# Broadcasting the first norm weight on the TensorEngine from a one-row load, with new staging tensors in the start-up SBUF overlay

A Trainium2 kernel in raw Bass, reviewed for correctness before it was run.

## The reference

~~~python
import jax, jax.numpy as jnp
from jax import lax
import numpy as np
D_MODEL = 1024
BATCH = 1
SEQ = 1024
DEPTH = 1
DEC_BATCH = 1
DEC_SEQ = 64
PAST_LEN = 256
CHUNK = 64
N_META = 16
D_CONV = D_MODEL // 2
CONV_WIDTH = 3
RET_HEADS = 4
RET_HEAD_DIM = 128
D_RET = RET_HEADS * RET_HEAD_DIM
D_MIX = D_CONV + D_RET
D_FF = 4 * D_MODEL
ROPE_BASE = 10000.0
NORM_EPS = 1e-6
GN_EPS = 1e-5
D_IN = 3 * D_CONV + 4 * D_RET
IN_SPLITS = (D_CONV, 2 * D_CONV, 3 * D_CONV, 3 * D_CONV + D_RET, 3 * D_CONV + 2 * D_RET, 3 * D_CONV + 3 * D_RET)
kernel_name = "hymba_shortconv_retnet_stream_step"
def rmsnorm(x, w):
    xf = x.astype(jnp.float32)
    y = xf * lax.rsqrt(jnp.mean(xf * xf, axis=-1, keepdims=True) + NORM_EPS)
    return (y * w.astype(jnp.float32)).astype(x.dtype)
def rotary(x, pos):
    half = RET_HEAD_DIM // 2
    inv_freq = ROPE_BASE ** (-jnp.arange(half, dtype=jnp.float32) / half)
    ang = pos[:, None] * inv_freq[None, :]
    cos = jnp.cos(ang)[None, :, None, :]
    sin = jnp.sin(ang)[None, :, None, :]
    x1, x2 = x[..., :half], x[..., half:]
    return jnp.concatenate([x1 * cos - x2 * sin, x1 * sin + x2 * cos], axis=-1)
def retention_log_gamma():
    return jnp.log(1.0 - 2.0 ** (-5.0 - jnp.arange(RET_HEADS, dtype=jnp.float32)))
def retention_block(q, k, v, s, log_gamma):
    L = q.shape[1]
    idx = jnp.arange(L, dtype=jnp.float32)
    diff = idx[:, None] - idx[None, :]
    decay = jnp.where(diff[None] >= 0,
                      jnp.exp(jnp.maximum(diff, 0.0)[None] * log_gamma[:, None, None]), 0.0)
    scores = jnp.einsum("bihd,bjhd->bhij", q, k) * decay[None]
    inner = jnp.einsum("bhij,bjhe->bihe", scores, v)
    cross_decay = jnp.exp((idx + 1.0)[:, None] * log_gamma[None, :])
    cross = jnp.einsum("bihd,bhde->bihe", q, s) * cross_decay[None, :, :, None]
    k_decay = jnp.exp((L - 1.0 - idx)[:, None] * log_gamma[None, :])
    s_new = jnp.exp(L * log_gamma)[None, :, None, None] * s + jnp.einsum(
        "bjhd,bjhe,jh->bhde", k, v, k_decay)
    return inner + cross, s_new
def retention_seq(q, k, v, s, lead):
    log_gamma = retention_log_gamma()
    outs = []
    if lead > 0:
        o, s = retention_block(q[:, :lead], k[:, :lead], v[:, :lead], s, log_gamma)
        outs.append(o)
        q, k, v = q[:, lead:], k[:, lead:], v[:, lead:]
    bsz, T = q.shape[0], q.shape[1]
    if T <= CHUNK:
        o, s = retention_block(q, k, v, s, log_gamma)
        outs.append(o)
    else:
        nc = T // CHUNK
        def to_chunks(a):
            return a.reshape(bsz, nc, CHUNK, RET_HEADS, RET_HEAD_DIM).transpose(1, 0, 2, 3, 4)
        def step(state, qkv):
            qc, kc, vc = qkv
            oc, state = retention_block(qc, kc, vc, state, log_gamma)
            return state, oc
        s, o = lax.scan(step, s, (to_chunks(q), to_chunks(k), to_chunks(v)))
        outs.append(o.transpose(1, 0, 2, 3, 4).reshape(bsz, T, RET_HEADS, RET_HEAD_DIM))
    o = jnp.concatenate(outs, axis=1) if len(outs) > 1 else outs[0]
    return o, s
def hybrid_layer(h, pos, conv_hist, ret_state, lead,
                 norm_mix_w, w_in, conv_w, ret_gn_w, w_out, norm_ffn_w, w_up, w_down):
    bsz, T, _ = h.shape
    hn = rmsnorm(h, norm_mix_w)
    proj = hn @ w_in
    xt, b_gate, c_gate, q, k, v, g = jnp.split(proj, IN_SPLITS, axis=-1)
    ucat = jnp.concatenate([conv_hist.astype(h.dtype), c_gate * xt], axis=1)
    conv_y = conv_w[0] * ucat[:, :T] + conv_w[1] * ucat[:, 1:T + 1] + conv_w[2] * ucat[:, 2:]
    conv_out = b_gate * conv_y
    new_hist = ucat[:, T:]
    def heads(a):
        return a.astype(jnp.float32).reshape(bsz, T, RET_HEADS, RET_HEAD_DIM)
    qh = rotary(heads(q), pos)
    kh = rotary(heads(k), pos) * (RET_HEAD_DIM ** -0.5)
    vh = heads(v)
    o, new_state = retention_seq(qh, kh, vh, ret_state.astype(jnp.float32), lead)
    mu = jnp.mean(o, axis=-1, keepdims=True)
    var = jnp.mean(jnp.square(o - mu), axis=-1, keepdims=True)
    o = ((o - mu) * lax.rsqrt(var + GN_EPS)).reshape(bsz, T, D_RET) * ret_gn_w.astype(jnp.float32)
    ret_out = (jax.nn.silu(g.astype(jnp.float32)) * o).astype(h.dtype)
    h = h + jnp.concatenate([conv_out, ret_out], axis=-1) @ w_out
    f = jnp.square(jax.nn.relu(rmsnorm(h, norm_ffn_w) @ w_up)) @ w_down
    return h + f, new_hist, new_state.astype(h.dtype)
def setup_inputs(seed: int = 0) -> dict:
    key = jax.random.key(seed)
    ks = jax.random.split(key, 14)
    f32 = jnp.float32
    return {
        "x_prompt": jax.random.normal(ks[0], (BATCH, SEQ, D_MODEL), f32),
        "x_sample": jax.random.normal(ks[1], (DEC_BATCH, DEC_SEQ, D_MODEL), f32),
        "state_conv": jax.random.normal(ks[2], (DEPTH, DEC_BATCH, CONV_WIDTH - 1, D_CONV), f32),
        "state_ret": 0.5 * jax.random.normal(ks[3], (DEPTH, DEC_BATCH, RET_HEADS, RET_HEAD_DIM, RET_HEAD_DIM), f32),
        "meta_tokens": jax.random.normal(ks[4], (N_META, D_MODEL), f32),
        "norm_mix_w": 1.0 + 0.02 * jax.random.normal(ks[5], (DEPTH, D_MODEL), f32),
        "w_in": jax.random.normal(ks[6], (DEPTH, D_MODEL, D_IN), f32) * D_MODEL ** -0.5,
        "conv_w": jax.random.normal(ks[7], (DEPTH, CONV_WIDTH, D_CONV), f32) * CONV_WIDTH ** -0.5,
        "ret_gn_w": 1.0 + 0.02 * jax.random.normal(ks[8], (DEPTH, D_RET), f32),
        "w_out": jax.random.normal(ks[9], (DEPTH, D_MIX, D_MODEL), f32) * D_MIX ** -0.5,
        "norm_ffn_w": 1.0 + 0.02 * jax.random.normal(ks[10], (DEPTH, D_MODEL), f32),
        "w_up": jax.random.normal(ks[11], (DEPTH, D_MODEL, D_FF), f32) * D_MODEL ** -0.5,
        "w_down": jax.random.normal(ks[12], (DEPTH, D_FF, D_MODEL), f32) * D_FF ** -0.5,
        "norm_final_w": 1.0 + 0.02 * jax.random.normal(ks[13], (D_MODEL,), f32),
    }
def reference(x_prompt, x_sample, state_conv, state_ret, meta_tokens, norm_mix_w, w_in, conv_w,
              ret_gn_w, w_out, norm_ffn_w, w_up, w_down, norm_final_w):
    bp = x_prompt.shape[0]
    meta = jnp.broadcast_to(meta_tokens[None].astype(x_prompt.dtype), (bp, N_META, D_MODEL))
    hp = jnp.concatenate([meta, x_prompt], axis=1)
    pos_p = jnp.arange(hp.shape[1], dtype=jnp.float32) - float(N_META)
    hs = x_sample
    pos_s = jnp.arange(x_sample.shape[1], dtype=jnp.float32) + float(PAST_LEN)
    zero_hist = jnp.zeros((bp, CONV_WIDTH - 1, D_CONV), x_prompt.dtype)
    zero_ret = jnp.zeros((bp, RET_HEADS, RET_HEAD_DIM, RET_HEAD_DIM), jnp.float32)
    conv_p, ret_p, conv_s, ret_s = [], [], [], []
    for l in range(DEPTH):
        params = (norm_mix_w[l], w_in[l], conv_w[l], ret_gn_w[l], w_out[l], norm_ffn_w[l], w_up[l], w_down[l])
        hp, cp, rp = hybrid_layer(hp, pos_p, zero_hist, zero_ret, N_META, *params)
        hs, cs, rs = hybrid_layer(hs, pos_s, state_conv[l], state_ret[l], 0, *params)
        conv_p.append(cp)
        ret_p.append(rp)
        conv_s.append(cs)
        ret_s.append(rs)
    y_prompt = rmsnorm(hp[:, N_META:], norm_final_w)
    y_sample = rmsnorm(hs, norm_final_w)
    return (y_prompt, y_sample, jnp.stack(conv_p), jnp.stack(ret_p), jnp.stack(conv_s), jnp.stack(ret_s))
_drawn_inputs = setup_inputs
def setup_inputs(seed=0):
    import zlib
    import numpy as np
    out = dict(_drawn_inputs(seed))
    spreads = {}
    factors = {'ret_gn_w': 21.857, 'norm_ffn_w': 10.561, 'norm_final_w': 20.413, 'state_conv': 5.04}
    for name, (base, spread) in spreads.items():
        noise = np.random.default_rng([zlib.crc32(name.encode()), seed]).standard_normal(out[name].shape)
        drawn = base * np.exp(spread * noise) if base else spread * noise
        out[name] = __import__('jax').numpy.asarray(drawn.astype(out[name].dtype))
    for name, factor in factors.items():
        out[name] = (out[name] * factor).astype(out[name].dtype)
    return out
~~~

## The kernel before

This version passed the check below.

Parts that the change does not touch are left out, as marked.

~~~python
from contextlib import ExitStack
import numpy as np
import concourse.bass as bass
from concourse import mybir
F32 = mybir.dt.float32
F32R = mybir.dt.float32r
ALU = mybir.AluOpType
ACT = mybir.ActivationFunctionType
P = 128
D = 1024
SEQ = 1024
SAMPLE = 64
PAST = 256
META = 16
DC = 512
HEADS = 4
HD = 128
FF = 4 * D
DIN = 3 * DC + 4 * HEADS * HD
EPS = 1e-6
GN_EPS = 1e-5
KT = D // P
TX = META + SEQ + SAMPLE
TY = SEQ + SAMPLE
TP = TY + SAMPLE
TILES = (TY + P - 1) // P
XTILES = (TX + P - 1) // P
BLK = 368
CGX = [(0, 368), (368, 368), (736, 368)]
CGQ = [(16, 352), (368, 368), (736, 368)]
CGY = [(0, 368), (368, 368), (736, 352)]
CONV = [(0, SEQ, META - 2), (SEQ, SAMPLE, META + SEQ)]
UNITS = [("v", 3 * DC + 2 * DC, CGX), ("k", 3 * DC + DC, CGX), ("q", 3 * DC, CGQ),
         ("g", 3 * DC + 3 * DC, CGQ), ("xt", 0, CGX), ("c", 2 * DC, CGX), ("b", DC, CGQ)]
NU = len(UNITS)
HALVES = 2 * NU
STEPS = ["vA", "vB", "vC", "kC", "UC", "kA", "UA", "sC", "sA", "oC", "oA", "kB", "UB", "tC", "tA",
         "sB", "oB", "tB"]
FIRST = {"vA": (2, 0), "vB": (2, 1), "vC": (2, 2), "kC": (2, 3), "UC": (2, 4), "kA": (2, 5), "UA": (3, 0)}
AFTER = {(1, 1): "vA", (1, 2): "vB", (1, 3): "vC", (2, 2): "kC", (2, 3): "UC", (2, 4): "kA",
         (2, 5): "UA", (3, 2): "sC", (3, 3): "sA", (3, 4): "oC", (3, 5): "oA", (4, 0): "kB",
         (4, 1): "UB", (4, 2): "tC", (4, 3): "tA", (4, 4): "sB", (5, 1): "oB", (5, 5): "tB"}
NS = len(STEPS)
AFTER_FIRST = {**{at: s for at, s in AFTER.items() if s not in FIRST}, **{at: s for s, at in FIRST.items()}}
BY_ACT = ["vA", "vB", "vC", "kC", "kA", "kB"]
BY_DVE = [s for s in STEPS if s not in BY_ACT]
ACT_UNITS = ["v", "g", "xt"]
DVE_UNITS = ["k", "q", "c", "b"]
MIX_PARTS = ["tC", "tA", "tB", 0, 1, 2]
KORDER = [4, 5, 6, 7, 0, 1, 2, 3]
GROUPS = 8
FT = FF // GROUPS // P
# ... lines 53 to 74 left out
def build(nc, x_prompt, x_sample, state_conv, state_ret, meta_tokens, norm_mix_w, w_in, conv_w, ret_gn_w,
# ... lines 76 to 78 left out
    with ctx:
# ... lines 80 to 105 left out
        r_norm = region(4096)
        normw = sb("normw", [P, D], r_norm)
        kd = sb("kd", [P, 4, HD], r_norm)
        kdC = sb("kdC", [P, 2, HD], r_norm + 2048)
# ... lines 110 to 113 left out
        mv = sb("mv", [P, 2], region(8))
        gs = sb("gs", [P, 3, 4], region(48))
        small = sb("small", [P, 4, 4], region(64))
        inv_ms = sb("inv_ms", [P, TILES], region(36))
        eps = sb("eps", [P, 1], region(4))
        r3 = place["at"]
        v_tok = sb("v_tok", [P, 10, HD], region(10 * HD * 4))
        u = sb("u", [P, TX + 2], region((TX + 2) * 4))
        y = sb("y", [P, TY], region(TY * 4))
        cos_t = sb("cos_t", [P, TX], region(TX * 4))
        sin_t = sb("sin_t", [P, TX], region(TX * 4))
        qT = sb("qT", [P, TY], region(TY * 4))
        kT = sb("kT", [P, TX], region(TX * 4))
        vg = sb("vg", [P, TX], region(TX * 4))
        sm = sb("sm", [P, 4, P], region(2048))
        on = sb("on", [P, 4, HD], region(2048))
        st = sb("st", [P, 5, HD], region(2560))
        smC = sb("smC", [P, SAMPLE], region(256))
        onC = sb("onC", [P, HD], region(512))
        rot = sb("rot", [P, BLK], region(BLK * 4))
        hc = sb("hc", [P, NCONST], region(NCONST * 4))
        gnw = sb("gnw", [P, 1], region(4))
        cw = sb("cw", [P, 3], region(12))
        hist = sb("hist", [P, 2], region(8))
        ncp = sb("ncp", [P, HEADS, 2], region(32))
        ncs = sb("ncs", [P, HEADS, 2], region(32))
        end2 = place["at"]
        place["at"] = r3
        kx_hi = sb("kx_hi", [P, 2, 4, P], region(4096), F32R)
        kx_lo = sb("kx_lo", [P, 2, 4, P], region(4096), F32R)
        junk = sb("junk", [P, D], region(4096))
        place["at"] = r3
        h = sb("h", [P, TILES, D], region(TILES * D * 4))
        hw = sb("hw", [P, 2, D], region(2 * D * 4))
        rl = sb("rl", [P, 2, BLK], region(2 * BLK * 4))
        assert max(end2, place["at"]) <= nc.sbuf_usable_end, (end2, place["at"], nc.sbuf_usable_end)
        ps = [ctx.enter_context(nc.psum_tensor(f"ps{n}", [P, 512], F32)) for n in range(8)]
        def T1(t):
            return (1, 4) if t == 2 else [(2, 5), (6, 7)][t % 2]
        RET = [6, 7]
        OUT_PAIRS = [(4, 5), (6, 7)]
        def T3(t):
            return [(0, 1), (2, 3)][t % 2] if t < TILES - 1 else (6, 7)
        DOWN_ORDER = [*range(TILES - 2), TILES - 1, TILES - 2]
        DOWN_PAIRS = [(0, 1), (2, 3), (6, 7)]
        def sem(name):
            return ctx.enter_context(nc.semaphore(name))
        eps_ready = sem("eps_ready")
        warm_ready = sem("warm_ready")
        act_step = sem("act_step")
        const_in = sem("const_in")
        rope_in = sem("rope_in")
        x_in = [sem(f"x_in{n}") for n in range(4)]
        ss_ready = sem("ss_ready")
        sd_ready = sem("sd_ready")
        xn_ready = sem("xn_ready")
        xt_done = sem("xt_done")
        hn_hi_ready = sem("hn_hi_ready")
        hn_ready = sem("hn_ready")
        raw_in = [sem(f"raw_in{n}") for n in range(4)]
        w_hi = sem("w_hi")
        w_split = sem("w_split")
        w_used = sem("w_used")
        proj_done = sem("proj_done")
        proj_act = sem("proj_act")
        proj_dve = sem("proj_dve")
        ret_done = sem("ret_done")
        ret_act = sem("ret_act")
        ret_dve = sem("ret_dve")
        head_in = sem("head_in")
        var_ready = sem("var_ready")
        gsd_ready = sem("gsd_ready")
        mix_hi_ready = sem("mix_hi_ready")
        mix_ready = sem("mix_ready")
        s_new_out = sem("s_new_out")
        s_end_out = sem("s_end_out")
        conv_out = sem("conv_out")
        normw_in = sem("normw_in")
        h_in = sem("h_in")
        h_rest_in = sem("h_rest_in")
        out_done = sem("out_done")
        out_taken = sem("out_taken")
# ... lines 196 to 214 left out
        NX = 3
# ... lines 216 to 232 left out
        X_COUNT = []
# ... lines 234 to 243 left out
        H_OUT = HALVES * HEADS
        H_FFN = H_OUT + 2 * KT
        FFN_ORDER = []
# ... lines 247 to 249 left out
        NF = len(FFN_ORDER)
# ... lines 251 to 258 left out
        @block.sync
        def _(sp):
            def load_x(t):
                if t >= 4:
                    sp.wait_ge(xt_done, t - 3)
                for src, at, n in x_rows(t):
                    sp.dma_start(xr[at:at + n, t % 4, :], src).then_inc(x_in[t % 4], 16)
            def load_in(i, n, slot=None):
                off = UNITS[n // 2][1] + i * P
                s = n % 2 if slot is None else slot
                sp.dma_start(raw[:, s, :].rearrange("p (k c) -> p k c", k=4),
                             w_in_t[:, 4 * (n % 2):4 * (n % 2) + 4, bass.ds(off, P)]).then_inc(raw_in[s], 16)
            def iteration(i, first):
                for n in range(HALVES):
                    if not (first and n < 4):
                        sp.wait_ge(w_split, i * HALVES + n - 1)
                        load_in(i, n)
                    if n == 3:
                        sp.wait_ge(proj_dve, NX + i * 12)
                        sp.dma_start(hc[:, :], c_head[bass.ds(i, 1), :, :].rearrange("a p c -> p (a c)")).then_inc(head_in, 16)
                        sp.dma_start(s_in[:, :], state_ret[0, 0, bass.ds(i, 1), :, :].rearrange("a p c -> p (a c)")).then_inc(head_in, 16)
                        sp.dma_start(gnw[:, :], ret_gn_w[0:1, bass.ds(i * P, P)].rearrange("a p -> p a")).then_inc(head_in, 16)
                        sp.dma_start(cw[:, :], conv_w[0, :, bass.ds(i * P, P)].rearrange("w p -> p w"), allow_slow_non_contiguous=True).then_inc(head_in, 16)
                        sp.dma_start(hist[:, :], state_conv[0, 0, :, bass.ds(i * P, P)].rearrange("w p -> p w"), allow_slow_non_contiguous=True).then_inc(head_in, 16)
                    if n == 9:
                        sp.wait_ge(ret_dve, i * len(BY_DVE) + n_dve("UC"))
                        sp.dma_start(new_ret_sample[0, 0, bass.ds(i, 1), :, :].rearrange("a p c -> p (a c)"), s_new[:, :]).then_inc(s_new_out, 16)
                    if n == 12:
                        sp.wait_ge(ret_dve, i * len(BY_DVE) + n_dve("UB"))
                        sp.dma_start(new_ret_prompt[0, 0, bass.ds(i, 1), :, :].rearrange("a p c -> p (a c)"), st[:, 8 % 5, :]).then_inc(s_end_out, 16)
            load_x(0)
            sp.dma_start(normw[:, :], norm_mix_w[0:1, :].broadcast_to([P, D])).then_inc(const_in, 16)
            sp.dma_start(ident[:, :], c_ident).then_inc(const_in, 16)
            load_x(1)
            load_x(2)
            load_in(0, 0)
            load_in(0, 1)
            load_x(3)
            load_in(0, 2, slot=2)
            load_in(0, 3, slot=3)
            for t in range(4, XTILES):
                load_x(t)
                if t == 5:
                    sp.dma_start(cos_t[:, :], c_cos).then_inc(rope_in, 16)
                    sp.dma_start(sin_t[:, :], c_sin).then_inc(rope_in, 16)
            sp.wait_ge(xn_ready, XTILES)
            iteration(0, True)
            with sp.Fori(1, HEADS) as i:
                iteration(i, False)
            def load_out(m):
                s, _ = raw_slot(H_OUT + m)
                if m >= 2:
                    sp.wait_ge(w_split, H_OUT + m - 3)
                k, nh = KORDER[m // 2], m % 2
                sp.dma_start(raw[:, s, :], w_out_t[:, k, nh * 512:nh * 512 + 512]).then_inc(raw_in[s], 16)
            for m in range(2 * KT):
                load_out(m)
            sp.wait_ge(mix_ready, len(MIX_PARTS) * HEADS)
            sp.wait_ge(s_new_out, 1 + 16 * HEADS)
            sp.wait_ge(s_end_out, 1 + 16 * HEADS)
            sp.dma_start(h[:, 0:2, :], xp_d[0:2 * P, :].rearrange("(t p) n -> p t n", p=P)).then_inc(h_in, 16)
            sp.dma_start(normw[:, :], norm_ffn_w[0:1, :].broadcast_to([P, D])).then_inc(normw_in, 16)
            for w in range(2):
                sp.dma_start(new_conv_prompt[0, 0].rearrange("w (i p) -> p i w", p=P)[:, :, w], ncp[:, :, w],
                             allow_slow_non_contiguous=True).then_inc(conv_out, 16)
                sp.dma_start(new_conv_sample[0, 0].rearrange("w (i p) -> p i w", p=P)[:, :, w], ncs[:, :, w],
                             allow_slow_non_contiguous=True).then_inc(conv_out, 16)
            sp.dma_start(h[:, 2:8, :], xp_d[2 * P:, :].rearrange("(t p) n -> p t n", p=P)).then_inc(h_rest_in, 16)
            sp.wait_ge(conv_out, 64)
# ... lines 328 to 346 left out
            sp.wait_ge(hw_ready, TILES)
            sp.dma_start(normw[:, :], norm_final_w.rearrange("(a n) -> a n", a=1).broadcast_to([P, D])).then_inc(normw_in, 16)
            group(GROUPS - 1, True)
            for p, t in enumerate(DOWN_ORDER):
                dst = y_prompt[0, t * P:(t + 1) * P, :] if t < SEQ // P else y_sample[0]
# ... lines 352 to 358 left out
        def _(act):
# ... lines 360 to 376 left out
            def hi_parts(t):
                n = xrows(t)
                act.wait_ge(xt_done, t + 1)
                for b in range(2):
                    act.activation(hn_hi[:, 4 * b:4 * b + 4, t * P:t * P + n],
                                   ps[T1(t)[b]][:, 0:4 * n].rearrange("p (k c) -> p k c", k=4),
                                   ACT.Copy).then_inc(hn_hi_ready, 1)
            def split_first_k(half):
                act.wait_ge(raw_in[2 + half], 16)
                act.activation(kx_hi[:, half], raw[:, 2 + half, :].rearrange("p (k c) -> p k c", k=4), ACT.Copy).then_inc(w_hi, 1)
            def take_v(i, j, count):
                act.wait_ge(proj_done, count)
                col, n = CGX[j]
                act.activation(vg[:, col:col + n], ps[j][:, 0:n], ACT.Copy).then_inc(proj_act, 1)
            act.wait_ge(eps_ready, 1)
            act.activation(small[:, 3, 3:4], eps[:, :], ACT.Sqrt)
# ... lines 393 to 395 left out
            for t in range(XTILES):
                if t == 1:
                    split_in(0, 0, first_v=True)
                    split_in(0, 1, first_v=True)
                hi_parts(t)
                if 1 <= t < XTILES - 2:
# ... lines 402 to 408 left out
            def take_unit(i, uname, j):
                act.wait_ge(proj_done, i * 3 * NU + 3 * [x[0] for x in UNITS].index(uname) + j + 1)
                set0 = [x[0] for x in UNITS].index(uname) % 2 * 3
                col, n = dict((x[0], x[2]) for x in UNITS)[uname][j]
                bank = ps[set0 + j]
                if uname == "v":
                    if j == 0:
# ... lines 416 to 497 left out
            split_in(0, 4)
            iteration(0, True, False)
            with act.Fori(1, HEADS - 1) as i:
                iteration(i, False, False)
            iteration(HEADS - 1, False, True)
            for m in range(4, 2 * KT):
                if m == 8:
                    act.wait_ge(proj_done, 3 * NU * HEADS)
                split_out(m)
            def ht_hi(t):
                n = rows(t)
                act.wait_ge(ht_done, t + 1)
                for b in range(2):
                    act.activation(mid_hi[:, 4 * b:4 * b + 4, t * P:t * P + n],
                                   ps[T3(t)[b]][:, 0:4 * n].rearrange("p (k c) -> p k c", k=4),
                                   ACT.Copy).then_inc(ht_hi_ready, 1)
            def split_ffn(g, kind, a, half):
# ... lines 515 to 527 left out
            def group(g, last):
                for p in range(8):
# ... lines 530 to 536 left out
                    if p % 2 == 1:
                        a = p // 2
                        for j in range(3):
                            n = 3 * a + j
                            w = CGY[j][1]
                            act.wait_ge(up_done, 12 * g + n + 1)
                            act.activation(rl[:, n % 2, 0:w], ps[a % 2 * 3 + j][:, 0:w], ACT.Relu).then_inc(relu_done, 1)
                            act.wait_ge(sq_done, 12 * g + n + 1)
                            act.activation(f_hi[:, a, CGY[j][0]:CGY[j][0] + w], sq[:, n % 2, 0:w], ACT.Copy).then_inc(f_hi_ready, 1)
# ... lines 546 to 559 left out
                        act.wait_ge(down_taken, 2 + 9 * g + p + 1)
                        act.activation(rl_flat[0:n, :], h[0:n, t, 512:1024], ACT.Square, accum_out=s1).then_inc(fin_step, 1)
                        act.wait_ge(fin_step, 3 * p + 3)
                        act.activation(sd, s1, ACT.Sqrt, scale=1.0 / D, bias=part).then_inc(fin_sd, 1)
            with act.Fori(0, GROUPS - 1) as g:
                group(g, False)
            group(GROUPS - 1, True)
        @block.vector
        def _(dve):
            chain = {"n": 0, "base": 0}
            def link(ins):
                chain["n"] += 1
                ins.then_inc(dve_step, 1)
                dve.wait_ge(dve_step, chain["n"] + chain["base"])
            def mean_square(src, n, slot):
                dve.bn_stats(bn[0:n, 0, :], src[:, 0:512])
                link(dve.bn_stats(bn[0:n, 1, :], src[:, 512:1024]))
                link(dve.bn_aggr(mv[0:n, :], bn[0:n, 0:2, :]))
                link(dve.scalar_tensor_tensor(small[0:n, slot, 0:1], mv[0:n, 0:1], mv[0:n, 0:1], mv[0:n, 1:2], ALU.mult, ALU.add))
                return dve.tensor_scalar(small[0:n, slot, 0:1], small[0:n, slot, 0:1], EPS, None, ALU.add)
            def split_in(i, n):
                dve.wait_ge(w_hi, i * HALVES + n + 1)
                s = n % 2
                dve.tensor_tensor(ws_lo[:, s], raw[:, s, :].rearrange("p (k c) -> p k c", k=4),
                                  ws_hi[:, s].bitcast(F32), ALU.subtract).then_inc(w_split, 1)
            dve.sem_inc(proj_dve, NX)
            dve.sem_inc(down_taken, 2)
            dve.sem_inc(s_new_out, 1)
            dve.sem_inc(s_end_out, 1)
            dve.memset(eps[:, :], EPS).then_inc(eps_ready, 1)
            dve.memset(on[:, :, :], 0.0).then_inc(warm_ready, 1)
            dve.wait_ge(const_in, 32)
            def normed(t):
                n = xrows(t)
                dve.wait_ge(sd_ready, t + 1)
                link(dve.reciprocal(small[0:n, t % 4, 2:3], small[0:n, t % 4, 1:2]))
                dve.scalar_tensor_tensor(xr[0:n, t % 4, :], xr[0:n, t % 4, :], small[0:n, t % 4, 2:3], normw[0:n, :],
                                         ALU.mult, ALU.mult).then_inc(xn_ready, 1)
            def lo_parts(t):
                n = xrows(t)
                for b in range(2):
                    dve.wait_ge(hn_hi_ready, 2 * t + b + 1)
                    sl = (slice(None), slice(4 * b, 4 * b + 4), slice(t * P, t * P + n))
                    last = dve.tensor_tensor(hn_lo[sl], ps[T1(t)[b]][:, 0:4 * n].rearrange("p (k c) -> p k c", k=4),
                                             hn_hi[sl].bitcast(F32), ALU.subtract)
                last.then_inc(hn_ready, 1)
            def split_first_k(half):
                dve.wait_ge(w_hi, 3 + half)
                dve.tensor_tensor(kx_lo[:, half], raw[:, 2 + half, :].rearrange("p (k c) -> p k c", k=4),
                                  kx_hi[:, half].bitcast(F32), ALU.subtract).then_inc(w_split, 1)
            link(dve.memset(onC[:, :], 0.0))
            names = [x[0] for x in UNITS]
            def rotary(dst, bank, col, n, at, before):
                dve.tensor_tensor(dst[:, at:at + n], bank[:, 0:n], cos_t[:, col:col + n], ALU.mult)
                dve.wait_ge(proj_dve, before)
                dve.tensor_tensor(rot[0:64, 0:n], bank[64:128, 0:n], sin_t[0:64, col:col + n], ALU.mult)
                link(dve.tensor_tensor(rot[64:128, 0:n], bank[0:64, 0:n], sin_t[64:128, col:col + n], ALU.mult))
                return dve.tensor_tensor(dst[:, at:at + n], dst[:, at:at + n], rot[:, 0:n], ALU.add)
            for t in range(3):
                normed(t)
            for t in range(XTILES):
                if 3 <= t < XTILES - 1:
# ... lines 622 to 632 left out
                if t == 5:
                    dve.wait_ge(proj_done, 2)
                    rotary(kT, ps[3], *CGX[0], CGX[0][0], NX).then_inc(proj_dve, 1)
            dve.wait_ge(proj_done, 4)
            rotary(kT, ps[4], *CGX[1], CGX[1][0], NX + 1).then_inc(proj_dve, 1)
            split_in(0, 4)
            dve.wait_ge(proj_done, 6)
            rotary(kT, ps[5], *CGX[2], CGX[2][0], NX + 2).then_inc(proj_dve, 1)
            def mix_lo(k, dst, at, src, col, n):
                hi = mid_hi[:, bass.ds(k, 1), col:col + n].rearrange("p a c -> p (a c)").bitcast(F32)
                return dve.tensor_tensor(dst[:, bass.ds(k, 1), at:at + n].rearrange("p a c -> p (a c)"), src, hi, ALU.subtract)
            def take_unit(i, uname, j):
                un = names.index(uname)
                dve.wait_ge(proj_done, i * 3 * NU + 3 * un + j + 1)
                bank = ps[un % 2 * 3 + j]
                col, n = UNITS[un][2][j]
                if uname == "k":
# ... lines 650 to 668 left out
            def conv(i):
# ... lines 670 to 672 left out
                for tap in (1, 2):
                    for a, w, s in CONV:
                        ins = dve.scalar_tensor_tensor(y[:, a:a + w], u[:, s + tap:s + tap + w], cw[:, tap:tap + 1],
                                                       y[:, a:a + w], ALU.mult, ALU.add)
                    link(ins)
            def take_step(i, name):
                bank = ps[RET[STEPS.index(name) % 2]]
                dve.wait_ge(ret_done, i * NS + n_step(name))
                if name == "UC":
# ... lines 682 to 686 left out
                elif name in ("UA", "UB"):
# ... lines 688 to 690 left out
                    for c in range(c0, c0 + 4):
                        ins = dve.scalar_tensor_tensor(st[:, (c + 1) % 5, :], st[:, c % 5, :], hc[:, C_G128:C_G128 + 1],
                                                       bank[:, (c - c0) * HD:(c - c0 + 1) * HD], ALU.mult, ALU.add)
                        if c < c0 + 3:
                            link(ins)
                    ins.then_inc(ret_dve, 1)
                elif name == "sC":
                    dve.tensor_tensor(smC[0:SAMPLE, :], bank[0:SAMPLE, 0:SAMPLE], hc[0:SAMPLE, 0:SAMPLE], ALU.mult).then_inc(ret_dve, 1)
                elif name in ("sA", "sB"):
                    mask = hc[:, 0:P].rearrange("p (a j) -> p a j", a=1).broadcast_to([P, 4, P])
                    dve.tensor_tensor(sm[:, :, :], bank[:, :].rearrange("p (c j) -> p c j", c=4), mask, ALU.mult).then_inc(ret_dve, 1)
                elif name in ("oC", "oA", "oB"):
                    w, n = (1, SAMPLE) if name == "oC" else (4, P)
                    for c in range(w):
                        ins = dve.bn_stats(bn[0:n, c, :], bank[0:n, c * HD:(c + 1) * HD])
                    link(ins)
                    m_even, s_even, m_odd, s_odd = (bn[0:n, 0:w, x] for x in (1, 2, 4, 5))
                    mean, diff, tot = (gs[0:n, x, 0:w] for x in range(3))
                    dve.tensor_tensor(mean, m_even, m_odd, ALU.add)
                    dve.tensor_tensor(diff, m_even, m_odd, ALU.subtract)
                    link(dve.tensor_tensor(tot, s_even, s_odd, ALU.add))
                    dve.tensor_scalar(mean, mean, 0.5, None, ALU.mult)
                    link(dve.scalar_tensor_tensor(diff, diff, 0.25, diff, ALU.mult, ALU.mult))
                    link(dve.scalar_tensor_tensor(tot, tot, 1.0 / HD, diff, ALU.mult, ALU.add))
                    ins = dve.tensor_scalar(small[0:n, 0, 0:w], tot, hc[0:n, C_C2:C_C2 + 1], GN_EPS, ALU.mult, ALU.add)
                    ins.then_inc(var_ready, 1)
                    dve.wait_ge(gsd_ready, i * 3 + ["oC", "oA", "oB"].index(name) + 1)
                    link(dve.reciprocal(small[0:n, 2, 0:w], small[0:n, 1, 0:w]))
                    link(dve.tensor_scalar(small[0:n, 3, 0:w], small[0:n, 2, 0:w], hc[0:n, C_C:C_C + 1], None, ALU.mult))
                    for c in range(w):
                        dst = onC[0:n, :] if name == "oC" else on[:, c, :]
# ... lines 722 to 756 left out
            LINKS = 32
# ... lines 758 to 768 left out
            def residual(t):
# ... lines 770 to 776 left out
                for nh in range(2):
                    sl = slice(nh * 512, nh * 512 + 512)
                    ins = dve.tensor_tensor(h[0:n, t, sl], ps[pair[nh]][0:n, :], h[0:n, t, sl], ALU.add)
                    if t == TILES - 1:
                        link(ins)
                        ins = dve.tensor_tensor(h[0:n, t, sl], ps[pair[nh]][n:2 * n, :], h[0:n, t, sl], ALU.add)
                ins.then_inc(out_taken, 1)
                dve.wait_ge(out_taken, t + 1)
                if t >= 2:
                    dve.wait_ge(ht_done, t - 1)
                dve.tensor_tensor(hw[0:n, t % 2, :], h[0:n, t, :], normw[0:n, :], ALU.mult).then_inc(hw_ready, 1)
            def inverse_ms(t):
                n = rows(t)
                link(mean_square(h[0:n, t, :], n, 0))
                dve.reciprocal(inv_ms[0:n, t:t + 1], small[0:n, 0, 0:1]).then_inc(ms2_ready, 1)
            def ht_lo(t):
                n = rows(t)
                for b in range(2):
                    dve.wait_ge(ht_hi_ready, 2 * t + b + 1)
                    sl = (slice(None), slice(4 * b, 4 * b + 4), slice(t * P, t * P + n))
                    last = dve.tensor_tensor(mid_lo[sl], ps[T3(t)[b]][:, 0:4 * n].rearrange("p (k c) -> p k c", k=4),
                                             mid_hi[sl].bitcast(F32), ALU.subtract)
                last.then_inc(ht_ready, 1)
# ... lines 800 to 824 left out
            def take_down(g, p, last):
# ... lines 826 to 828 left out
                for nh in range(2):
                    sl = slice(nh * 512, nh * 512 + 512)
                    dve.wait_ge(down_done, 2 * (9 * g + p) + nh + 1)
                    ins = dve.scalar_tensor_tensor(h[0:n, t, sl], ps[pair[nh]][0:n, :], inv_ms[0:n, t:t + 1], h[0:n, t, sl],
                                                   ALU.mult, ALU.add)
                    if t == TILES - 1:
                        link(ins)
                        ins = dve.scalar_tensor_tensor(h[0:n, t, sl], ps[pair[nh]][n:2 * n, :], inv_ms[0:n, t:t + 1],
                                                       h[0:n, t, sl], ALU.mult, ALU.add)
                    if last and nh == 0:
                        ins.then_inc(fin_half, 1)
                ins.then_inc(down_taken, 1)
            def final_norm(p):
                t = DOWN_ORDER[p]
                n = rows(t)
                dve.wait_ge(fin_sd, p + 1)
                link(dve.reciprocal(small[0:n, p % 4, 0:1], small[0:n, p % 4, 3:4]))
                if p >= 2:
                    dve.wait_ge(y_out[p % 2], 32 * (p // 2))
                for nh in range(2):
                    sl = slice(nh * 512, nh * 512 + 512)
                    dve.scalar_tensor_tensor(hw[0:n, p % 2, sl], h[0:n, t, sl], small[0:n, p % 4, 0:1],
                                             normw[0:n, sl], ALU.mult, ALU.mult).then_inc(y_ready, 1)
            def group(g, last):
                for p in range(8):
# ... lines 854 to 879 left out
            start = chain["n"]
            with dve.Fori(0, GROUPS - 1) as g:
                chain["base"] = g * 2
                group(g, False)
            assert chain["n"] == start + 2
            chain.update(n=start + (GROUPS - 1) * 2, base=0)
            dve.wait_ge(normw_in, 32)
            group(GROUPS - 1, True)
        @block.tensor
        def _(pe):
            def passes(out, a_hi, a_lo, b_hi, b_lo, start, stop):
                pe.matmul(out, a_hi, b_hi, start=start, stop=False)
                pe.matmul(out, a_hi, b_lo, start=False, stop=False)
                return pe.matmul(out, a_lo, b_hi, start=False, stop=stop)
            def passes_sample(out, a_hi_lo, b_hi, b_lo, start, stop):
                pe.matmul(out, a_hi_lo, b_hi, start=start, stop=False)
                return pe.matmul(out, a_hi_lo, b_lo, start=False, stop=stop)
            def transposed_x(t):
                n = xrows(t)
                pe.wait_ge(xn_ready, t + 1)
                if t >= 3:
                    pe.wait_ge(hn_ready, t - 1)
                for k in range(KT):
                    last = pe.transpose(ps[T1(t)[k // 4]][:, k % 4 * n:k % 4 * n + n],
                                        xr[0:n, t % 4, k * P:(k + 1) * P], ident[0:n, 0:n])
                last.then_inc(xt_done, 1)
            def keep_warm(times):
                for n in range(times):
                    pe.matmul(ps[0][:, :], on[:, 0, :], on[:, :, :].rearrange("p c e -> p (c e)"), start=True, stop=True)
            pe.wait_ge(warm_ready, 1)
            keep_warm(3)
            pe.wait_ge(const_in, 32)
            for t in range(3):
                transposed_x(t)
                keep_warm([2, 0, 3][t])
            for j, (col, w) in enumerate(CGX):
                pe.wait_ge(hn_ready, 3 * (j + 1))
                for un, (a_hi, a_lo) in enumerate(((ws_hi, ws_lo), (kx_hi, kx_lo))):
                    for half in range(2):
                        pe.wait_ge(w_split, 2 * un + half + 1)
                        for k in range(4):
                            kk = 4 * half + k
                            last = passes(ps[3 * un + j][:, 0:w], a_hi[:, half, k, :], a_lo[:, half, k, :],
                                          hn_hi[:, kk, col:col + w], hn_lo[:, kk, col:col + w],
                                          start=kk == 0, stop=kk == KT - 1)
                        if half == 1:
                            last.then_inc(proj_done, 1)
                        elif j == 2:
                            last.then_inc(w_used, 1)
                        if j < 2 and 2 * un + half < 3:
                            transposed_x(3 * (j + 1) + 2 * un + half)
            names = [x[0] for x in UNITS]
            def bank_free(i, un, j):
                name = names[un]
                if name == "v":
                    pe.wait_ge(proj_dve, i * 12 + j + 1)
                elif name == "q":
                    pe.wait_ge(proj_act, i * 9 + j + 1)
                elif name == "g":
                    pe.wait_ge(proj_dve, NX + i * 12 + j + 1)
                elif name == "xt":
                    pe.wait_ge(proj_dve, NX + i * 12 + 3 + j + 1)
# ... lines 942 to 945 left out
            def step(i, name):
                s = STEPS.index(name)
                out = ps[RET[s % 2]]
                if s < 2:
                    pe.wait_ge(proj_dve, NX + i * 12)
# ... lines 951 to 968 left out
                elif name == "UC":
                    pe.wait_ge(ret_act, i * len(BY_ACT) + n_act("kC"))
                    pe.matmul(out[:, 0:HD], kdC[0:META, 0, :], v_tok[0:META, 8, :], start=True, stop=True)
                    last = pe.matmul(out[:, HD:2 * HD], kdC[0:SAMPLE, 1, :], v_tok[0:SAMPLE, 9, :], start=True, stop=True)
                elif name in ("UA", "UB"):
                    pe.wait_ge(ret_act, i * len(BY_ACT) + n_act("kA" if name == "UA" else "kB"))
                    for c in range(4):
                        last = pe.matmul(out[:, c * HD:(c + 1) * HD], kd[:, c, :], v_tok[:, c0 + c, :], start=True, stop=True)
                elif name == "sC":
                    pe.wait_ge(proj_dve, NX + i * 12 + 6)
                    last = pe.matmul(out[0:SAMPLE, 0:SAMPLE], kT[:, META + SEQ:TX], qT[:, SEQ:TY], start=True, stop=True)
                elif name in ("sA", "sB"):
                    for c in range(4):
                        at = (c0 + c) * P
                        last = pe.matmul(out[:, c * P:(c + 1) * P], kT[:, META + at:META + at + P], qT[:, at:at + P], start=True, stop=True)
                elif name == "oC":
                    pe.wait_ge(ret_dve, i * len(BY_DVE) + n_dve("sC"))
                    pe.wait_ge(head_in, 16 * 5 * (i + 1))
                    pe.matmul(out[0:SAMPLE, 0:HD], qT[:, SEQ:TY], s_in[:, :], start=True, stop=False)
                    last = pe.matmul(out[0:SAMPLE, 0:HD], smC[0:SAMPLE, :], v_tok[0:SAMPLE, 9, :], start=False, stop=True)
                elif name in ("oA", "oB"):
                    pe.wait_ge(ret_dve, i * len(BY_DVE) + n_dve("sA" if name == "oA" else "sB"))
                    for c in range(4):
                        at = (c0 + c) * P
                        pe.matmul(out[:, c * HD:(c + 1) * HD], sm[:, c, :], v_tok[:, c0 + c, :], start=True, stop=False)
                        last = pe.matmul(out[:, c * HD:(c + 1) * HD], qT[:, at:at + P], st[:, (c0 + c) % 5, :], start=False, stop=True)
                elif name == "tC":
                    last = pe.transpose(out[:, 0:P], onC[:, :], ident[:, :])
# ... lines 997 to 1001 left out
            def iteration(i, first):
                after = AFTER_FIRST if first else AFTER
                for un in range(2 if first else 0, NU):
                    groups = UNITS[un][2]
                    for half in range(2):
                        n = 2 * un + half
                        pe.wait_ge(w_split, i * HALVES + n + 1)
                        for j, (col, w) in enumerate(groups):
                            if half == 0:
                                bank_free(i, un, j)
                            out = ps[un % 2 * 3 + j][:, 0:w]
                            for k in range(4):
                                kk = 4 * half + k
# ... lines 1015 to 1023 left out
                        if (un, 3 * half + 2) in after:
                            step(i, after[un, 3 * half + 2])
            iteration(0, True)
            with pe.Fori(1, HEADS) as i:
                iteration(i, False)
            def out_part(t, i, k):
                n = rows(t)
                for nh in range(2):
                    sl = slice(nh * 512, nh * 512 + 512)
                    if t == TILES - 1:
                        last = passes_sample(ps[OUT_PAIRS[t % 2][nh]][:, :], mid_hi[:, k, SEQ:TP], wo_hi[:, i, sl],
                                             wo_lo[:, i, sl], start=i == 0, stop=i == KT - 1)
                        continue
                    last = passes(ps[OUT_PAIRS[t % 2][nh]][0:n, :], mid_hi[:, k, t * P:t * P + n], mid_lo[:, k, t * P:t * P + n],
                                  wo_hi[:, i, sl], wo_lo[:, i, sl], start=i == 0, stop=i == KT - 1)
                return last
# ... lines 1040 to 1125 left out
_INS = ["x_prompt", "x_sample", "state_conv", "state_ret", "meta_tokens", "norm_mix_w", "w_in", "conv_w", "ret_gn_w",
        "w_out", "norm_ffn_w", "w_up", "w_down", "norm_final_w"]
_OUTS = [(1, SEQ, D), (1, SAMPLE, D), (1, 1, 2, DC), (1, 1, HEADS, HD, HD), (1, 1, 2, DC), (1, 1, HEADS, HD, HD)]
def kernel(**inputs):
# ... lines 1130 to 1133 left out
    for name, a in [(n, np.ascontiguousarray(inputs[n])) for n in _INS] + list(constants().items()):
        arrays[f"in_{name}"] = a
        args.append(nc.dram_tensor(f"in_{name}", a.shape, mybir.dt.from_np(a.dtype), kind="ExternalInput").ap())
    for i, shape in enumerate(_OUTS):
        args.append(nc.dram_tensor(f"out_{i}", shape, F32, kind="ExternalOutput").ap())
# ... lines 1139 to 1142 left out
~~~

## The change

The mixing-norm weight was spread over 128 partitions by a broadcast DMA that competed with the first x tiles at start-up. Now only one 4 KiB row is loaded. Two K=1 matmuls against a row of ones broadcast it into two PSUM banks that are idle at that point, and VectorE copies the banks into `normw`. The matmuls also stand in for part of the warm-up work, and the new row and ones tensors sit in the scratch overlay at `r3`.

~~~diff
--- before.py
+++ after.py
@@ -140,8 +140,10 @@
         end2 = place["at"]
         place["at"] = r3
         kx_hi = sb("kx_hi", [P, 2, 4, P], region(4096), F32R)
         kx_lo = sb("kx_lo", [P, 2, 4, P], region(4096), F32R)
+        norm_row = sb("norm_row", [1, D], region(4096))
+        ones = sb("ones", [1, P], region(512))
         junk = sb("junk", [P, D], region(4096))
         place["at"] = r3
         h = sb("h", [P, TILES, D], region(TILES * D * 4))
         hw = sb("hw", [P, 2, D], region(2 * D * 4))
@@ -161,8 +163,10 @@
         eps_ready = sem("eps_ready")
         warm_ready = sem("warm_ready")
         act_step = sem("act_step")
         const_in = sem("const_in")
+        norm_in = sem("norm_in")
+        norm_done = sem("norm_done")
         rope_in = sem("rope_in")
         x_in = [sem(f"x_in{n}") for n in range(4)]
         ss_ready = sem("ss_ready")
         sd_ready = sem("sd_ready")
@@ -285,10 +289,10 @@
                         sp.dma_start(new_ret_sample[0, 0, bass.ds(i, 1), :, :].rearrange("a p c -> p (a c)"), s_new[:, :]).then_inc(s_new_out, 16)
                     if n == 12:
                         sp.wait_ge(ret_dve, i * len(BY_DVE) + n_dve("UB"))
                         sp.dma_start(new_ret_prompt[0, 0, bass.ds(i, 1), :, :].rearrange("a p c -> p (a c)"), st[:, 8 % 5, :]).then_inc(s_end_out, 16)
+            sp.dma_start(norm_row[0:1, :], norm_mix_w[0:1, :]).then_inc(norm_in, 16)
             load_x(0)
-            sp.dma_start(normw[:, :], norm_mix_w[0:1, :].broadcast_to([P, D])).then_inc(const_in, 16)
             sp.dma_start(ident[:, :], c_ident).then_inc(const_in, 16)
             load_x(1)
             load_x(2)
             load_in(0, 0)
@@ -586,10 +590,13 @@
             dve.sem_inc(down_taken, 2)
             dve.sem_inc(s_new_out, 1)
             dve.sem_inc(s_end_out, 1)
             dve.memset(eps[:, :], EPS).then_inc(eps_ready, 1)
+            dve.memset(ones[:, :], 1.0)
             dve.memset(on[:, :, :], 0.0).then_inc(warm_ready, 1)
-            dve.wait_ge(const_in, 32)
+            dve.wait_ge(norm_done, 1)
+            for b in range(2):
+                link(dve.tensor_copy(normw[:, b * 512:b * 512 + 512], ps[3 + b][:, :]))
             def normed(t):
                 n = xrows(t)
                 dve.wait_ge(sd_ready, t + 1)
                 link(dve.reciprocal(small[0:n, t % 4, 2:3], small[0:n, t % 4, 1:2]))
@@ -906,10 +913,15 @@
             def keep_warm(times):
                 for n in range(times):
                     pe.matmul(ps[0][:, :], on[:, 0, :], on[:, :, :].rearrange("p c e -> p (c e)"), start=True, stop=True)
             pe.wait_ge(warm_ready, 1)
-            keep_warm(3)
-            pe.wait_ge(const_in, 32)
+            keep_warm(1)
+            pe.wait_ge(norm_in, 16)
+            for b in range(2):
+                last = pe.matmul(ps[3 + b][:, :], ones[0:1, :], norm_row[0:1, b * 512:b * 512 + 512], start=True, stop=True)
+            last.then_inc(norm_done, 1)
+            keep_warm(1)
+            pe.wait_ge(const_in, 16)
             for t in range(3):
                 transposed_x(t)
                 keep_warm([2, 0, 3][t])
             for j, (col, w) in enumerate(CGX):
~~~

## The check

The check is the build for the chip, then a run in the instruction-level simulator with its race detector on. The run must end, and the outputs must be finite and agree with the reference within bounds. The ways it can end:

A. it passes
B. a data race: two accesses to the same memory (SBUF, PSUM or DRAM) that nothing orders, a PSUM bank conflict among them
C. a semaphore race: a wait that different increments can meet, or an increment or clear that is not ordered with a wait and can change what the wait sees
D. deadlock or hang: instructions wait on each other for ever, whether the build finds the cycle, the simulator stops, or the run times out
E. NaN or inf turns up in an output or on the way
F. wrong values: finite, but they differ from the reference by more than the check allows
G. a read of memory that was never written or still holds another tile's data, or an access out of bounds
H. the build refuses the kernel: no space, an operand or instruction that the hardware rules do not allow, or a check of the builder such as low-precision accumulation
I. the chip stops the program with an error

## The review, before the run

**Most at risk: the overlay at `r3`.** The start-up tensors share bytes with the per-head tensors, so their offsets matter. Relative to `r3`, and taking `region` as packed, the head-phase set is:
- `v_tok` 0–5120
- `u` 5120–9544
- `y` 9544–13896
- `cos_t` 13896–18312
- `sin_t` from 18312

Before the change, `kx_hi` was 0–4096, `kx_lo` 4096–8192 and `junk` 8192–12288. `junk` therefore ended inside `y`, which nothing uses until the convolution.

The change puts `norm_row` (4096 bytes) and `ones` (512 bytes) ahead of `junk`. `norm_row` is now 8192–12288, `ones` 12288–12800 and `junk` 12800–16896. `junk` now covers the first 3000 bytes of `cos_t`: columns 274–1023 of `junk` are columns 0–749 of `cos_t`. Padding of some tens of bytes in `region` would not alter this. The only assert on this overlay compares the ends with `sbuf_usable_end` and does not see the overlap.

`cos_t` is live during start-up. SP issues `sp.dma_start(cos_t[:, :], c_cos)` right after `load_x(5)`, whose only wait is `xt_done >= 2`. That orders the load behind the transposes of tiles 0 and 1 and nothing later.

The uses of `junk` are in omitted lines. Its [P, D] shape and its place beside the x-phase tensors fit the discarded output of a ScalarE `Square` with `accum_out`, the form shown in the final norm. VectorE visibly computes no statistics before `normed(0..2)`. ScalarE's `if 1 <= t < XTILES - 2` fits statistics for tiles 3 to 8.

Those writes follow `hi_parts(1)` to `hi_parts(6)`, and the first of these also needs only `xt_done >= 2`. Tile 5's data is even issued by SP just before `cos_t`. No visible wait orders ScalarE's scratch writes against the `cos_t` DMA. VectorE's first `rotary(kT, ps[3], ...)` at t == 5 then reads `cos_t` while later squares may still be landing. This is an unordered write against write, and then write against read. If it went unreported, the cosines would be wrong.

**Checked and found safe:**
- `norm_row`: SP loads it first with `norm_in` +16, and PE waits `norm_in, 16`. Its bytes are old `junk` bytes under `u` and `y`, used only much later.
- `ones`: its memset has no increment, but the next VectorE memset carries `warm_ready`, and PE waits for that. The kernel already relies on in-order VectorE completion in `mean_square`.
- `ps[3]`, `ps[4]`: `last.then_inc(norm_done, 1)` sits on the second matmul, and VectorE waits `norm_done, 1`. The next writer of `ps[4]` is `transposed_x(2)`, which waits `xn_ready >= 3`, behind both linked copies in VectorE order. `ps[3]` is next written by the k projection, behind `hn_ready`.
- `normw`: both copies are linked before any `normed`. The later reload for `norm_ffn_w` is far downstream.
- `const_in`: only `ident` increments it among the visible lines, and PE now waits for 16. A hidden wait for 32 would hang, but ScalarE has no apparent need of `ident` or `normw`.
- Deadlock: PE needs the early memsets and one DMA, and VectorE then needs PE. There is no cycle. The two extra links move the Python chain count consistently.
- Shapes: K=1, M=128, N=512 in fp32 fills exactly one 2 KiB bank, which the Trainium skill's PSUM page allows. `start=True` overwrites stale data. Multiplying by 1.0 adds no sum.
- Warm-up: one fewer matmul on zeros affects only timing.

**Least trust:** the new address of `junk` against `cos_t`. The remaining doubt is whether the omitted statistics write `junk` for tiles late enough to be unordered with the load.

A 6%, B 86%, C 1%, D 2%, E 1%, F 2%, G 1%, H 1%, I 0%.

Forecast: B.

## The result

The version failed with a data race.

~~~text
RaceCondition: Single-core race (core 0)
WRITE(cos_t_79) without proper synchronization with prior op WRITE(junk_100) which is Activation instruction #14, but this WRITE is only synchronized with Activation instructions through #5. The current op is SDMA packets on HWDGE queue of SP (qSPDynamicHW) engines 0,1,2,3,4,5,6,7,8,9,10,11,12,13,14,15 (#13 on engine 0).
Prior Instruction I-598 : ACT Activation wait:S[ss_ready]>=3 out=[dt.float32@junk_100_set:[[1024, 128], [1, 1024]], dt.float32@small_73_set+12:[[16, 128], [1, 1]]] in=[dt.float32@xr_58_set+3072:[[4096, 128], [1, 1024]], 0, 1, 0] func=ActivationFunctionType.Square  update:S[ss_ready]++1
Current Instruction I-122 :  SP DMACopy out=[dt.float32@cos_t_79_set:[[1104, 128], [1, 1104]]] in=[dt.float32@in_c_cos_set:[[1104, 128], [1, 1104]]] queue=qSPDynamicHW mode=Copy oob_is_err=True cce_op=AluOpType.bypass single_packet=False ant_dge_precooked=True  update:S[rope_in]+=16
~~~

## The repair

A later version passed the same check. Against the failing version:

~~~diff
--- before.py
+++ after.py
@@ -135,21 +135,21 @@
         gnw = sb("gnw", [P, 1], region(4))
         cw = sb("cw", [P, 3], region(12))
         hist = sb("hist", [P, 2], region(8))
         ncp = sb("ncp", [P, HEADS, 2], region(32))
         ncs = sb("ncs", [P, HEADS, 2], region(32))
         end2 = place["at"]
         place["at"] = r3
         kx_hi = sb("kx_hi", [P, 2, 4, P], region(4096), F32R)
         kx_lo = sb("kx_lo", [P, 2, 4, P], region(4096), F32R)
+        junk = sb("junk", [P, D], region(4096))
         norm_row = sb("norm_row", [1, D], region(4096))
         ones = sb("ones", [1, P], region(512))
-        junk = sb("junk", [P, D], region(4096))
         place["at"] = r3
         h = sb("h", [P, TILES, D], region(TILES * D * 4))
         hw = sb("hw", [P, 2, D], region(2 * D * 4))
         rl = sb("rl", [P, 2, BLK], region(2 * BLK * 4))
         assert max(end2, place["at"]) <= nc.sbuf_usable_end, (end2, place["at"], nc.sbuf_usable_end)
         ps = [ctx.enter_context(nc.psum_tensor(f"ps{n}", [P, 512], F32)) for n in range(8)]
         def T1(t):
             return (1, 4) if t == 2 else [(2, 5), (6, 7)][t % 2]
         RET = [6, 7]
~~~

## Why

**The fault.** The start-up tensors begin again at `place["at"] = r3`, so they share bytes with the per-head tensors. With `region` taken as packed, `cos_t` lies at bytes 13896–18312 from `r3`, after `v_tok` (5120), `u` (4424) and `y` (4352).

Before the change, `junk` followed `kx_hi` and `kx_lo` at 8192–12288 and ended inside `y`, which is unused that early. The change put these two lines ahead of it:

`norm_row = sb("norm_row", [1, D], region(4096))`
`ones = sb("ones", [1, P], region(512))`

They moved `junk` to 12800–16896. Its last 3000 bytes now lie on columns 0–749 of `cos_t`. The assert on the layout checks only the end of the space, so the build says nothing.

**The order of events.** The prior instruction is a ScalarE `Square` with output `junk` and an accumulator output. Its input starts at `xr` element 3072, which is slot 3, and it waits `S[ss_ready]>=3` before adding one. It is therefore the fourth square, tile 3.

In the ScalarE loop it stands after `hi_parts(1)`, whose wait is `xt_done >= 2`. On SP, `sp.dma_start(cos_t[:, :], c_cos)` follows `load_x(5)`, whose wait is also `xt_done >= 2`. Both start from the same event and neither waits for the other.

The message's numbers fit a count. It assumes that omitted lines 393–395 hold one `Square` and one `Sqrt` for each of tiles 0 to 2, and that each split is one activation.
- The warm-up `Sqrt` is #1, and the statistics of tiles 0 to 2 are #2–#7.
- `hi_parts(0)` is #8–#9, the two splits are #10–#11 and `hi_parts(1)` is #12–#13.
- The square of tile 3 is then #14, as printed.
- `xt_done >= 2` reaches back through `xn_ready` and `sd_ready` to the `Sqrt` of tile 1, which is #5, also as printed.

**The repair.** It moves the `junk` line back ahead of `norm_row` and `ones`. `junk` returns to 8192–12288, clear of `cos_t`. That move is the whole repair. The matmuls, semaphores and copies of the change stay as they were and were not at fault.

`norm_row` (12288–16384) now lies partly and `ones` (16384–16896) wholly on `cos_t`, but their uses are ordered before its load. Their last readers are the two PE matmuls. `norm_done` lets VectorE copy into `normw`, `normed` then raises `xn_ready`, the transposes raise `xt_done`, and SP waits for that before it issues the `cos_t` load. So this is a cure and not a silenced check: the tensor written throughout start-up leaves the bytes, and the two finished early take its place.

**Not settled.** The exact addresses depend on `region`, whose lines are left out. The message names one pair only, so whether later squares or the `cos_t` read in `rotary` would also be reported is not shown.

## On a chip

It would very likely do harm: squares of later tiles can land on `cos_t` after its load, and `rotary` would then read squared activations as cosines. This rests on the code, where tile 8 is loaded only after the `cos_t` DMA is issued and, as inferred from the loop bound and the printed square of tile 3, its square still writes `junk`, and on the Trainium skill's page "Trainium Architecture — The Big Picture", which calls unsynchronised concurrent access to the same memory a real hazard. No chip run is shown.

## The review in hindsight

The review was right, and its pair of writers is the one the tool printed. The deciding step was to lay both overlays out in bytes: "`junk` now covers the first 3000 bytes of `cos_t`".

It then compared the waits on each side and found that SP's load and the first of ScalarE's squares in the loop both wait for `xt_done >= 2`, with no visible wait between them. That turned an overlap into an unordered one.

The use of `junk` was in lines left out. The review inferred a `Square` with `accum_out` for tiles 3 to 8 from the tensor's shape and the loop bound, and said that this was its remaining doubt. The message shows such a square, for tile 3. No real flaw shows in the argument.

## What to carry to other kernels

When a tensor is inserted into a hand-laid overlay, recompute the offset of every tensor after it and list which tensors of the other overlays each one now covers. An assert on the total size does not see this. For each new overlap, find the wait that orders the last use of the old tensor before the first write of the new one. Two engines that wait for the same semaphore value are not ordered against each other by that wait. Scratch that is rewritten throughout a phase belongs over bytes that nothing else loads, writes or reads in that phase; where tensors that are finished early share bytes with a later load, check that a chain of waits runs from their last use to that load.
